# A change to a kernel

A Trainium2 kernel in raw Bass. Each change is traced through the code before it is run; then its result is given, and at the end why.

## The inputs

From the reference program:

~~~python
D_MODEL = 2048
BATCH = 1
SEQ = 256
DEPTH = 1
HEAD_DIM = 128
A_HEADS = 12
DILATED_PATTERNS = ((128, 1), (512, 4), (2048, 16))
B_HEADS = 8
M_HEADS = 4
M_HEAD_DIM = 256
MEM_LEN = 256
A_WIDTH = A_HEADS * HEAD_DIM
B_WIDTH = B_HEADS * HEAD_DIM
M_WIDTH = M_HEADS * M_HEAD_DIM
N_BRANCH = 3
BLK = 128
REL_BUCKETS = 32
REL_MAX_DIST = 2048
EPS = 1e-6
IN_WIDTHS = (A_WIDTH, A_WIDTH, A_WIDTH, A_WIDTH,
             B_WIDTH, B_WIDTH, B_WIDTH, B_WIDTH, B_HEADS,
             M_WIDTH, M_WIDTH, N_BRANCH * D_MODEL)
IN_COLS = 4 * A_WIDTH + 4 * B_WIDTH + B_HEADS + 2 * M_WIDTH + N_BRANCH * D_MODEL
kernel_name = "hybrid_gated_dilated_fox_memory_block"
_drawn_inputs = setup_inputs
def setup_inputs(seed: int = 0) -> dict:
    key = jax.random.key(seed)
    ks = jax.random.split(key, 20)
    f32 = jnp.float32
    def gain(k, shape):
        return 1.0 + 0.02 * jax.random.normal(k, shape, f32)
    return {
        "x": jax.random.normal(ks[0], (BATCH, SEQ, D_MODEL), f32),
        "mem": jax.random.normal(ks[1], (BATCH, MEM_LEN, D_MODEL), f32),
        "norm_g": gain(ks[2], (DEPTH, D_MODEL)),
        "mem_norm_g": gain(ks[3], (DEPTH, D_MODEL)),
        "w_in": jax.random.normal(ks[4], (DEPTH, D_MODEL, IN_COLS), f32) * D_MODEL ** -0.5,
        "b_forget": jnp.linspace(2.0, 6.0, B_HEADS, dtype=f32)[None]
                    + 0.1 * jax.random.normal(ks[5], (DEPTH, B_HEADS), f32),
        "b_gate": 0.02 * jax.random.normal(ks[6], (DEPTH, N_BRANCH, D_MODEL), f32),
        "rel_bias": 0.1 * jax.random.normal(ks[7], (REL_BUCKETS, A_HEADS), f32),
        "q_norm_a": gain(ks[8], (DEPTH, HEAD_DIM)),
        "k_norm_a": gain(ks[9], (DEPTH, HEAD_DIM)),
        "q_norm_b": gain(ks[10], (DEPTH, HEAD_DIM)),
        "k_norm_b": gain(ks[11], (DEPTH, HEAD_DIM)),
        "q_norm_m": gain(ks[12], (DEPTH, M_HEAD_DIM)),
        "k_norm_m": gain(ks[13], (DEPTH, M_HEAD_DIM)),
        "w_mem_kv": jax.random.normal(ks[14], (DEPTH, D_MODEL, 2 * M_WIDTH), f32) * D_MODEL ** -0.5,
        "w_proj_a": jax.random.normal(ks[15], (DEPTH, A_WIDTH, D_MODEL), f32) * A_WIDTH ** -0.5,
        "w_proj_b": jax.random.normal(ks[16], (DEPTH, B_WIDTH, D_MODEL), f32) * B_WIDTH ** -0.5,
        "w_proj_m": jax.random.normal(ks[17], (DEPTH, M_WIDTH, D_MODEL), f32) * M_WIDTH ** -0.5,
        "w_out": jax.random.normal(ks[18], (DEPTH, D_MODEL, D_MODEL), f32) * D_MODEL ** -0.5,
    }
def setup_inputs(seed=0):
    import zlib
    import numpy as np
    out = dict(_drawn_inputs(seed))
    spreads = {}
    factors = {'norm_g': 8.0,
     'mem_norm_g': 8.0,
     'b_gate': 8.0,
     'rel_bias': 8.0,
     'q_norm_a': 8.0,
     'k_norm_a': 8.0,
     'q_norm_b': 8.0,
     'k_norm_b': 8.0,
     'q_norm_m': 8.0,
     'k_norm_m': 8.0}
    for name, (base, spread) in spreads.items():
        noise = np.random.default_rng([zlib.crc32(name.encode()), seed]).standard_normal(out[name].shape)
        drawn = base * np.exp(spread * noise) if base else spread * noise
        out[name] = __import__('jax').numpy.asarray(drawn.astype(out[name].dtype))
    for name, factor in factors.items():
        out[name] = (out[name] * factor).astype(out[name].dtype)
    return out
~~~

## The kernel

This version passes the check below. Parts that the changes do not touch are left out, as marked.

~~~python
import math
import numpy as np
import concourse.bass as bass
from concourse import mybir
from concourse.alu_op_type import AluOpType as ALU
F32 = mybir.dt.float32
F32R = mybir.dt.float32r
ACT = mybir.ActivationFunctionType
AX = mybir.AxisListType
P = 128
D = 2048
S = 256
TT = S // P
KT = D // P
CW = 512
A_HEADS, B_HEADS, M_HEADS, HD, MD = 12, 8, 4, 128, 256
# ... lines 17 to 27 left out
UK = 2
RING = 4
CU = KT // UK
BODY_U = 4 * CU
PROJ_K = (MW // P, AW // P, BW // P)
MERGE_U = 3 * CU + sum(PROJ_K) // UK
M_GROUPS = MW // CW
A_GROUPS = AW // CW
B_GROUPS = BW // CW
AB_GROUPS = A_GROUPS + B_GROUPS
GROUPS = M_GROUPS + AB_GROUPS
LAST_M = M_GROUPS
NCH = D // CW
OZ_M, OZ_A, OZ_B = 0, PROJ_K[0], PROJ_K[0] + PROJ_K[1]
SEG = 3 * P
S_SCORES = 1
S_PV = 14
U_Z = (2, 3)
U_LOGITS = (3, 5)
U_PROBS = (4, 6)
U_OZ = (17, 18)
U_SQ = (10, 18)
U_NORM = (13, 21)
U_TURN = (15, 23)
U_SCALE = 22
U_BIAS = 28
U_CROW = (27, 28)
U_FORGET = (30, 31)
L_TURN = (11, 15)
U_PROBT = 9
U_PCOPY = 14
L_PROBT = 8
L_OZT = 13
L_MERGEDT = 6
U_OZT = 19
U_QSPLIT, U_KSPLIT, U_VSPLIT, U_PSPLIT = 24, 29, 30, 15
M_LATER = 3
# ... lines 65 to 70 stand in the diff
U_LAST_MIX, U_LAST_TURN, L_LAST_TURN, U_LAST_SPLIT = (1, 2), 3, 5, (9, 10)
OUT_RUNS = ((0, 0, 12), (1, 0, 12), (0, 12, KT), (1, 12, KT), (2, 0, KT), (3, 0, KT))
OUT_UNITS = [(n, k) for n, k0, k1 in OUT_RUNS for k in range(k0, k1, UK)]
OUT_END = [max(s for s, (m, _) in enumerate(OUT_UNITS) if m == n) + 1 for n in range(D // CW)]
U_RESULT = ((15, 15), (18, 19), (26, 27))
U_STORE = (18, 21, 29)
U_V = (27, 28)
U_GATHER = (14, 17)
U_GATHER_LATER = ((8, 11), (13, 16))
def last_use(slot, n):
    return max(x for x in range(n) if x % RING == slot)
def fixed(n, value):
    return isinstance(n, int) and n == value
def hybrid_block(nc, x, mem, norm_g, mem_norm_g, w_in, b_forget, b_gate, rel_bias,
                 q_norm_a, k_norm_a, q_norm_b, k_norm_b, q_norm_m, k_norm_m,
                 w_mem_kv, w_proj_a, w_proj_b, w_proj_m, w_out, consts, onehot, out):
    def sb(name, shape, dt=F32):
        return nc.alloc_sbuf_tensor(name, shape, dt)
    hT = [sb("hT_hi", [P, KT, S], F32R), sb("hT_lo", [P, KT, S], F32R)]
    mT = [sb("mT_hi", [P, KT, S], F32R), sb("mT_lo", [P, KT, S], F32R)]
    ozT = [sb("ozT_hi", [P, sum(PROJ_K), S], F32R), sb("ozT_lo", [P, sum(PROJ_K), S], F32R)]
    raw = sb("w_raw", [P, RING, LK, CW])
    whi = sb("w_hi", [P, RING, UK, CW], F32R)
    wlo = sb("w_lo", [P, RING, UK, CW], F32R)
# ... lines 95 to 97 left out
    qT = part(0, 1024).rearrange("p (t b s) -> p t b s", t=TT, b=4)
    kT = part(1024, 1024).rearrange("p (i t b s) -> p t b i s", i=4, t=TT, b=4)
# ... lines 100 to 102 left out
    probs = part(5120, 4 * SEG).rearrange("p (h c) -> p h c", h=4)
    probs_m = part(5120, 1024).rearrange("p (h t c) -> p h t c", h=2, t=TT)
    bias = part(5120 + 4 * SEG, 4 * SEG).rearrange("p (h c) -> p h c", h=4)
    squares32 = part(5120 + 4 * SEG, 1024)
    prob_blocks = {"m": 4 * TT, "ab": 4 * 3}
    prob_flat = {k: part(5120, n * P) for k, n in prob_blocks.items()}
    prob_squares = {k: part(5120 + 4 * SEG, n * P) for k, n in prob_blocks.items()}
    prob_blocks["last"], prob_flat["last"], prob_squares["last"] = 4 * 3, prob_flat["ab"], part(0, 4 * SEG)
# ... lines 111 to 118 left out
    late_q = [m[:, 0:2].rearrange("p k s -> p (k s)") for m in mT]
    late_k = [m[:, 4:8].rearrange("p k s -> p (k s)") for m in mT]
# ... lines 121 to 124 left out
    fbT = part(7936, S)[0:2 * B_HEADS]
    cT = part(7936, S)[0:B_HEADS]
    gates = [part(at, 1024).rearrange("p (t c) -> p t c", t=TT) for at in (4096, 1024, 2048)]
    merged, product = silz, qn
    gate_b = part(5120 + 4 * SEG, 3 * CW).rearrange("p (i c) -> p i c", i=3)
    res = [part(0, 1024), part(1024, 1024), part(5120, 1024), part(5120 + 4 * SEG, 1024)]
    res = [r.rearrange("p (t c) -> p t c", t=TT) for r in res]
    cst = sb("cst", [P, P + S + S])
    ident = cst[:, 0:P]
    tri = cst[:, P:P + S]
    causal = cst[:, P + S:P + 2 * S]
    oh = sb("oh", [33, SEG])
# ... lines 137 to 164 left out
    rel_dram = nc.dram_tensor("rel_by_distance", (A_HEADS, SEG), F32, kind="Internal").ap()
    crow_dram = nc.dram_tensor("forget_sums", (B_HEADS, S), F32, kind="Internal").ap()
    bias_dram = nc.dram_tensor("bias_tiles", (AB_GROUPS, P, 4, SEG), F32, kind="Internal").ap()
# ... lines 168 to 172 left out
    acc = [[nc.alloc_psum_tensor(f"acc{c}{t}", [P, CW], F32) for t in range(TT)] for c in range(2)]
    side = [nc.alloc_psum_tensor(f"side{i}", [P, CW], F32) for i in range(4)]
    x_banks = side + acc[1] + side[0:2]
    def x_bank(k):
        return (acc[1][0] if k == 1 else x_banks[k // 2])[:, k % 2 * S:k % 2 * S + S]
    sem = nc.alloc_semaphore
    load_in = [sem(f"load_in{i}") for i in range(RING)]
    x_in = [sem(f"x_in{i}") for i in range(len(U_X))]
    first_tile_in, first_half_in = [sem(f"first_tile_in{i}") for i in range(UK)], sem("first_half_in")
# ... lines 182 to 185 left out
    tail_done = sem("tail_done")
    chunk_taken = sem("chunk_taken")
# ... lines 188 to 203 left out
    res_in, out_sem = sem("res_in"), sem("out_sem")
# ... lines 205 to 210 left out
    out_v = out.rearrange("b (t p) d -> (b p) t d", p=P)
# ... lines 212 to 218 left out
    def body_chunks(kind, b):
        if kind == "m":
            return [(w_in_v[:, :, M0:], b * CW), (w_kv_v, b * CW), (w_kv_v[:, :, MW:], b * CW),
                    (w_in_v[:, :, M0 + MW:], b * CW)]
        if kind == "a":
            return [(w_in_v[:, :, i * AW:], b * CW) for i in range(4)]
        return [(w_in_v[:, :, B0 + i * BW - A_GROUPS * CW:], b * CW) for i in range(4)]
    def x_cols(b):
        return slice(X_COLS[b], X_COLS[b + 1])
    block = nc.Block()
    with block as block:
        @block.sync
        def _(sp):
            sp.dma_start(ident, consts[:, 0:P]).then_inc(ident_in, 16)
            sp.dma_start(gx_rows, norm_g.rearrange("l (k p) -> (l k) p", p=P)).then_inc(g_in, 16)
            def load(view, col, k, slot):
                sp.dma_start(raw[:, slot], view[:, k:k + LK, bass.ds(col, CW)]).then_inc(load_in[slot], 16)
            def mem_half(i):
                cols = slice(i * D // 2, (i + 1) * D // 2)
                sp.dma_start(mem_sb[:, :, cols], mem_v[:, :, cols]).then_inc(mem_in[i], 16)
            def sp_x(b):
                sp.dma_start(x_sb[:, :, x_cols(b)], x_v[:, :, x_cols(b)]).then_inc(x_in[b], 16)
            def loads(chunks, u0, before, beside=None):
                i = 0
                for view, col, tiles in chunks:
                    for k in range(0, tiles, LK):
                        slot = i % RING
                        if i >= RING:
                            sp.wait_ge(lo_done, u0 + 2 * (i - RING) + 2)
                        elif before is not None:
                            sp.wait_ge(lo_done, u0 + 2 * (last_use(slot, before) - before) + 2)
                        if before is None and i == 0:
                            for j in range(UK):
                                sp.dma_start(raw[:, 0, j], view[:, j, bass.ds(col, CW)]).then_inc(first_tile_in[j], 16)
                                if j == 0:
                                    sp_x(1)
                            sp.dma_start(raw[:, 0, UK:], view[:, UK:LK, bass.ds(col, CW)]).then_inc(load_in[0], 16)
                            sp_x(2)
                        elif before is None and i == 1:
                            sp.dma_start(raw[:, 1, 0:UK], view[:, k:k + UK, bass.ds(col, CW)])\
                              .then_inc(first_half_in, 16)
                            sp.dma_start(raw[:, 1, UK:], view[:, k + UK:k + LK, bass.ds(col, CW)])\
# ... lines 261 to 275 left out
            def spread(dram, tile, signal):
                for i in range(4):
                    rows = slice(32 * i, 32 * i + 32)
# ... lines 279 to 361 left out
            def merge(n, first, u0, before):
                c = (n - first) * CW
                views = [(w_in_v[:, :, G0 + i * D:], KT) for i in (2, 0, 1)]
                views += [(w_pm, PROJ_K[0]), (w_pa, PROJ_K[1]), (w_pb, PROJ_K[2])]
                def beside(i):
                    if fixed(n, 0):
                        prob_turn("last", GROUPS - 1, i)
                        oz_turn(GROUPS - 1, i)
                    else:
                        merged_turn(n - 1, i)
                loads([(w[:, :, first * CW:], c, tiles) for w, tiles in views], u0, before, beside)
            m0 = GROUPS * BODY_U
            merge(0, 0, m0, 2 * CU)
            with sp.Fori(1, NCH) as n:
                merge(n, 1, m0 + n * MERGE_U, MERGE_U // 2)
            def last_turn(i):
                if i == L_LAST_TURN:
                    sp.wait_ge(m_turned, NCH)
                    spread(turn_dram[2], last_squares, m_out)
                if i == L_LAST_TURN + 1:
                    sp.wait_ge(m_out, 64 * NCH)
                    gather(part(3 * 1024, 1024), turn_dram[2], m_in)
            loads([(w_o[:, k0:k1], n * CW, k1 - k0) for n, k0, k1 in OUT_RUNS], m0 + NCH * MERGE_U, MERGE_U // 2,
                  last_turn)
        @block.gpsimd
        def _(pool):
# ... lines 388 to 390 left out
            with nc.allow_non_contiguous_dma(reason="vectors of a few hundred words, once"):
                for i, (g, w) in enumerate(((q_norm_a, 1), (k_norm_a, 1), (q_norm_b, 1), (k_norm_b, 1),
# ... lines 393 to 418 left out
            with pool.Fori(2 * M_GROUPS + 2, 2 * GROUPS) as i:
# ... lines 420 to 422 left out
        def _(act):
            def hi(u0, s, lc, before=BODY_U):
                ld = s // 2
                slot = ld % RING
                if fixed(u0, 0) and s == 0:
                    for j in range(UK):
                        token_hi(j)
                        act.wait_ge(first_tile_in[j], 16)
                        act.activation(whi[:, 0, j], raw[:, 0, j], ACT.Copy)\
# ... lines 432 to 435 left out
                else:
                    act.wait_ge(load_in[slot], 16 * lc[slot] + 16 * (ld // RING + 1))
                if s >= RING:
                    act.wait_ge(unit_used, u0 + s - RING + 1)
                elif not fixed(u0, 0):
                    act.wait_ge(unit_used, u0 + last_use(s, before) - before + 1)
                act.activation(whi[:, s % RING], raw[:, slot, UK * (s % 2):UK * (s % 2) + UK], ACT.Copy)\
# ... lines 443 to 451 left out
            def gather_bias(g, piece):
                c0, n, d0 = ((0, 2 * P, 0), (P, P, 2 * P))[piece]
                src = bass.AP(rel_dram.tensor, g * 4 * SEG + P - 1 + c0, [[SEG, 4], [-1, P], [1, n]])
                act.dma_start(bias_dram[g, :, :, d0:d0 + n].rearrange("p h c -> h p c"), src).then_inc(bias_out, 16)
            def beside_first(s):
                for i, (u, c0, n) in enumerate(U_SUMX[0]):
# ... lines 458 to 471 left out
                if s in U_MEM_SPLIT:
# ... lines 473 to 477 left out
                    for b in (n % 2 * 2, n % 2 * 2 + 1):
                        k = 4 * c + b
                        o = act.activation(mT[0][:, k].rearrange("p (i u) -> p i u", i=4), landed[:, b], ACT.Copy,
# ... lines 481 to 488 left out
                if s == 11:
                    act.wait_ge(pre["dvec"], 1)
                    act.activation(dvec, side[2][0:A_HEADS, 0:SEG], ACT.Copy).then_inc(pre["dvec_sb"], 1)
# ... lines 492 to 503 left out
            def beside_second(s):
                if s in U_CROW:
# ... lines 506 to 509 left out
                    act.dma_start((probs, bias)[i][:, :, 0:S], rows.to_broadcast([P, 4, S]))\
# ... lines 511 to 516 left out
            def square(kind, w, c, norm, t):
# ... lines 518 to 525 left out
                act.activation(qn[:, t], acc[w][t][:], ACT.Square, scale=rsx[:, r:r + 1]).then_inc(squares, 1)
            def z_post(g, t):
# ... lines 528 to 533 left out
                act.activation(silz[:, t], acc[1][t][:], ACT.Tanh, scale=hrx[:, t:t + 1]).then_inc(z_tanh, 1)
# ... lines 535 to 552 left out
            def exps(kind, a, step):
                act.wait_ge(logits_done, 2 * a + step + 1)
                if kind == "m":
# ... lines 556 to 558 left out
                    for t in range(TT):
                        i = 2 * step + t
                        o = act.activation(probs_m[:, step, t], side[step][:, t * S:(t + 1) * S], ACT.Exp,
                                           bias=rmin[:, i:i + 1], scale=-1.0, accum_out=den[:, i:i + 1])
                else:
                    for h in (2 * step, 2 * step + 1):
# ... lines 565 to 583 left out
            def split_qkv(g, s):
# ... lines 585 to 591 left out
                if s == U_VSPLIT:
                    act.wait_ge(chunk_taken, 8 * g + 6)
# ... lines 594 to 605 left out
            def body(kind, g, b, lc, attn):
                u0 = g * BODY_U
                for s in range(BODY_U):
# ... lines 609 to 611 left out
                    hi(u0, s, lc)
# ... lines 613 to 646 left out
            per = 2 * CU // RING
# ... lines 648 to 654 left out
            m0 = GROUPS * BODY_U
            base = [GROUPS * per] * 4
            merge_l = [len(range(s, MERGE_U // 2, RING)) for s in range(RING)]
            def merged_split(n, t):
                act.wait_ge(m_in, 16 * n + 16)
                act.wait_ge(unit_used, (LAST_M + 1) * BODY_U)
                dst = mT[0][:, bass.ds(4 * n, 4), t * P:(t + 1) * P].rearrange("p b (i s) -> p b i s", i=4)
                act.activation(dst, oz_landed[:, t], ACT.Copy).then_inc(m_hi, 1)
            def merge(n, attn):
                lc = [base[s] + n * merge_l[s] for s in range(RING)]
                for s in range(MERGE_U):
                    hi(m0 + n * MERGE_U, s, lc, BODY_U if attn else MERGE_U)
# ... lines 667 to 672 left out
                    if s == 7:
                        if attn:
                            act.wait_ge(logits_done, 2 * GROUPS)
                            for i, src in enumerate((2, 0, 1)):
                                act.dma_start(gate_b[:, i], b_gate[0, src:src + 1, 0:CW].to_broadcast([P, CW]))\
                                   .then_inc(gb_in, 16)
                        else:
                            act.wait_ge(chunk_taken, 2 * (4 * GROUPS + 6 * n))
                            for i, src in enumerate((2, 0, 1)):
                                act.dma_start(gate_b[:, i], b_gate[0, src:src + 1, bass.ds(n * CW, CW)]
                                              .to_broadcast([P, CW])).then_inc(gb_in, 16)
                    for i in range(3):
                        for t in range(TT):
                            if s == 8 * i + 11 + t:
                                act.wait_ge(chunk_taken, 2 * (4 * GROUPS + 6 * n) + 2 * i + t + 1)
                                act.activation(gates[i][:, t], gates[i][:, t], ACT.Tanh, scale=0.5)\
                                   .then_inc(gate_tanh, 1)
            merge(0, ("ab", GROUPS - 1, OZ_A + 4 * (AB_GROUPS - 1)))
            with act.Fori(1, NCH) as n:
                merge(n, None)
            lc = [base[s] + NCH * merge_l[s] for s in range(RING)]
            u0 = m0 + NCH * MERGE_U
            act.wait_ge(chunk_taken, 2 * (4 * GROUPS + 6 * NCH - 1))
            for n in range(NCH):
                act.dma_start(res[n], x_c[:, :, n * CW:(n + 1) * CW]).then_inc(res_in, 16)
            for s in range(NCH * CU):
                hi(u0, s, lc, MERGE_U)
                if s in U_LAST_SPLIT:
                    merged_split(NCH - 1, U_LAST_SPLIT.index(s))
                if s in U_STORE:
# ... lines 703 to 712 stand in the diff
                if fixed(u0, 0) and s == 0:
                    for j in range(UK):
                        token_lo(j)
                        dve.wait_ge(*((hi_done, 1) if j else (pre["w_hi"], 1)))
                        dve.tensor_tensor(wlo[:, 0, j], raw[:, 0, j], whi[:, 0, j].bitcast(F32), ALU.subtract)\
                           .then_inc(lo_done if j else pre["w_lo"], 1)
                    return
                dve.wait_ge(hi_done, u0 + s + 1)
                dve.tensor_tensor(wlo[:, s % RING], raw[:, (s // 2) % RING, UK * (s % 2):UK * (s % 2) + UK],
                                  whi[:, s % RING].bitcast(F32), ALU.subtract).then_inc(lo_done, 1)
            def chain(name, n, ins):
                ins.then_inc(pre[name], 1)
                dve.wait_ge(pre[name], n)
            def token_squares(i, c0, n):
                dve.wait_ge(pre["xT"], (c0 + n) // 256)
                xr = x_sb[:, 1, c0:c0 + n]
                dve.tensor_tensor_reduce(out=xr, in0=xr, in1=xr, scale=1.0, scalar=0.0, op0=ALU.mult,
                                         op1=ALU.add, accum_out=sqx[:, 1, i:i + 1]).then_inc(pre["sumx1"], 1)
            def token_lo(k):
                dve.wait_ge(pre["gx"], 1)
                dve.wait_ge(pre["x_hi"], k + 1 if k < 2 else k // 2 * 2 + 2)
                dve.scalar_tensor_tensor(hT[1][:, k], x_bank(k), gx[:, k:k + 1], hT[0][:, k].bitcast(F32),
                                         ALU.mult, ALU.subtract).then_inc(pre["x_lo"], 1)
            def norm_sums(g, norm, kind):
# ... lines 737 to 741 left out
                dve.tensor_scalar(ms[:, 0:2 * heads], ss[:, 0:2 * heads], 1.0 / dim, EPS, ALU.mult, ALU.add)\
                   .then_inc(means, 1)
            def normalise(kind, norm, w, t):
# ... lines 745 to 750 left out
                dve.scalar_tensor_tensor(qn[:, t].rearrange("p (h d) -> p h d", d=dim),
                                         acc[w][t][:].rearrange("p (h d) -> p h d", d=dim), rsx[:, x:x + 1], r,
                                         ALU.mult, ALU.mult).then_inc(chunk_taken, 1)
            def turn(g, norm, w):
                dve.wait_ge(chunk_taken, 8 * g + 2 * w + 2)
# ... lines 756 to 765 left out
            def silu(g, t):
                dve.wait_ge(z_tanh, 2 * g + t + 1)
                dve.scalar_tensor_tensor(silz[:, t], silz[:, t], 1.0, acc[1][t][:], ALU.add, ALU.mult)\
                   .then_inc(chunk_taken, 1)
            def logits(kind, a, step):
                dve.wait_ge(scores_done, 2 * a + step + 1)
                if kind == "m":
                    dve.tensor_reduce(rmin[:, 2 * step:2 * step + 2], side[step][:].rearrange("p (t c) -> p t c", t=TT),
# ... lines 774 to 782 left out
                dve.memset(spare[:, step:step + 1], 0.0)
                for h in (2 * step, 2 * step + 1):
                    for i, c0, n in ((2 * h, 0, 2 * P), (2 * h + 1, 2 * P, P)):
                        o = dve.tensor_tensor_reduce(out=probs[:, h, c0:c0 + n], in0=side[h][:, c0:c0 + n],
                                                     in1=bias[:, h, c0:c0 + n], scale=1.0, scalar=3e38,
                                                     op0=ALU.add, op1=ALU.min, accum_out=rmin[:, i:i + 1])
                o.then_inc(logits_done, 1)
            def turn_probs(kind, a):
# ... lines 791 to 793 left out
                elif fixed(a, GROUPS - 1):
                    dve.wait_ge(scores_done, 2 * GROUPS)
# ... lines 796 to 802 left out
            def half_inverse(kind, a):
# ... lines 804 to 807 left out
                for t in range(TT):
                    first = t if kind == "m" else 1 - t
                    o = dve.tensor_scalar(rden[:, first:n:2], inv[:, first:n:2], hrx[:, t:t + 1], None, ALU.mult)
                o.then_inc(rden_done, 1)
            def gate_output(kind, a, step):
                dve.wait_ge(pv_done, 2 * a + step + 1)
                dve.wait_ge(rden_done, a + 1)
                dve.wait_ge(chunk_taken, 8 * a + 8)
                for j in range(2):
                    for t in range(TT):
                        if kind == "m":
                            if j:
                                continue
                            i, c0, n, ps = 2 * step + t, step * MD, MD, side[step][:, t * MD:(t + 1) * MD]
                        else:
                            h = 2 * step + j
                            i, c0, n = 2 * h + 1 - t, h * HD, HD
                            ps = side[step][:, j * S + t * P:j * S + (t + 1) * P]
                        o = dve.scalar_tensor_tensor(silz[:, t, c0:c0 + n], ps, rden[:, i:i + 1],
                                                     silz[:, t, c0:c0 + n], ALU.mult, ALU.mult)
# ... lines 828 to 834 left out
            def split_oz(k0, a, t):
                dve.wait_ge(oz_hi, 2 * a + t + 1)
                hi, lo = (o[:, bass.ds(k0, 4), t * P:(t + 1) * P].rearrange("p b (i s) -> p b i s", i=4) for o in ozT)
                dve.tensor_tensor(lo, oz_landed[:, t], hi.bitcast(F32), ALU.subtract).then_inc(oz_lo, 1)
            def attention(kind, a, k0, s):
                if s in U_LOGITS:
                    logits(kind, a, U_LOGITS.index(s))
                if s == U_PROBT:
                    turn_probs("last" if fixed(a, GROUPS - 1) else kind, a)
                if s == U_PCOPY:
                    order_probs("last" if fixed(a, GROUPS - 1) else kind, a)
# ... lines 846 to 876 left out
            def forget_bias(i):
                tile = (probs, bias)[i]
                for h in range(4):
                    hh = 4 * i + h
                    o = dve.scalar_tensor_tensor(tile[:, h, 2 * P:], tile[:, h, 0:P], ccol[:, 0, hh:hh + 1],
                                                 causal[:, P:], ALU.subtract, ALU.add)
                o.then_inc(pre["fbias"], 1)
                dve.wait_ge(pre["fbias"], 2 * i + 1)
                for h in range(4):
                    hh = 4 * i + h
                    o = dve.scalar_tensor_tensor(tile[:, h, 0:2 * P], tile[:, h, 0:2 * P], ccol[:, 1, hh:hh + 1],
                                                 causal[:, 0:2 * P], ALU.subtract, ALU.add)
                o.then_inc(pre["fbias"], 1)
            def mem_turn(c):
# ... lines 891 to 893 left out
                cols = slice(c * 512, (c + 1) * 512)
                for t in range(TT):
                    o = dve.transpose(mem_squares.rearrange("p (j b t s) -> p t b j s", j=4, b=4, t=TT)[:, t],
                                      mem_sb[:, t, cols].rearrange("p (b j s) -> p b j s", b=4, j=4))
                o.then_inc(pre["mem_turned"], 1)
            def beside_first(s):
                for i, (u, c0, n) in enumerate(U_SUMX[1]):
                    if s == u:
                        token_squares(i, c0, n)
                if s == 8:
# ... lines 904 to 907 left out
                    dve.tensor_scalar(msx[:, 0:2], ssx[:, 0:2], 1.0 / D, EPS, ALU.mult, ALU.add)\
                       .then_inc(pre["meanx"], 1)
                    dve.wait_ge(small_in, 16 * 9)
                    for i in range(AB_GROUPS):
                        c = 0 if i < A_GROUPS else 2
                        dve.scalar_tensor_tensor(gq[:, i:i + 1], gains[:, c:c + 1], -HD ** -0.5,
                                                 gains[:, c + 1:c + 2], ALU.mult, ALU.mult)
                    dve.scalar_tensor_tensor(gq[:, AB_GROUPS:], gains[:, 4:6], -MD ** -0.5, gains[:, 6:8],
                                             ALU.mult, ALU.mult).then_inc(pre["gains"], 1)
                if s == 13:
                    dve.wait_ge(pre["summ"], TT)
                    dve.tensor_scalar(msx[:, 2:4], ssx[:, 2:4], 1.0 / D, EPS, ALU.mult, ALU.add)\
                       .then_inc(pre["meanm"], 1)
                if s == 13:
                    dve.wait_ge(pre["rootx"], 1)
                    dve.tensor_scalar(hrx[:], rsx[:, 0:2], 0.5, None, ALU.mult).then_inc(pre["halfx"], 1)
# ... lines 924 to 928 left out
                if s in U_MEM_SPLIT:
# ... lines 930 to 933 left out
                    for b in (n % 2 * 2, n % 2 * 2 + 1):
                        k = 4 * c + b
                        hi, lo_ = (m[:, k].rearrange("p (i u) -> p i u", i=4) for m in mT)
                        o = dve.scalar_tensor_tensor(lo_, landed[:, b], gm[:, k:k + 1], hi.bitcast(F32),
                                                     ALU.mult, ALU.subtract)
                    o.then_inc(pre["mT_lo"], 1)
                if s == 14:
                    dve.wait_ge(pre["fbT"], 1)
                    dve.tensor_copy(fbT, side[0][0:2 * B_HEADS, 0:S]).then_inc(pre["fbT_sb"], 1)
                if s == 16:
                    dve.wait_ge(pre["fb"], 1)
                    both = side[1][:, 0:TT * 2 * B_HEADS].rearrange("p (t w h) -> p t w h", t=TT, w=2)
                    for t in range(TT):
                        o = dve.scalar_tensor_tensor(ls[1][:, t], both[:, t, 1], rsx[:, t:t + 1], bf[:],
                                                     ALU.mult, ALU.add)
                    chain("vb", 1, o)
                    for t in range(TT):
                        o = dve.scalar_tensor_tensor(ls[0][:, t], both[:, t, 0], rsx[:, t:t + 1], ls[1][:, t],
                                                     ALU.mult, ALU.add)
                    chain("v0", 1, o)
                    chain("v1", 1, dve.tensor_scalar(ls[1][:], ls[0][:], -1.0, None, ALU.mult))
                    dve.tensor_tensor(ls[2][:], ls[0][:], ls[1][:], ALU.min).then_inc(pre["vneg"], 1)
                if s == 18:
                    dve.wait_ge(pre["e"], 1)
                    dve.tensor_scalar(ls[4][:], ls[3][:], 1.0, None, ALU.add).then_inc(pre["u"], 1)
                if s == 20:
                    dve.wait_ge(pre["ln"], 1)
                    chain("log1p", 1, dve.tensor_scalar(ls[1][:], ls[4][:], -1.0, None, ALU.add))
                    chain("log1p", 2, dve.tensor_tensor(ls[2][:], ls[3][:], ls[1][:], ALU.subtract))
                    chain("log1p", 3, dve.reciprocal(ls[6][:], ls[4][:]))
                    chain("log1p", 4, dve.tensor_tensor(ls[1][:], ls[2][:], ls[6][:], ALU.mult))
                    chain("log1p", 5, dve.tensor_tensor(ls[2][:], ls[1][:], ls[5][:], ALU.add))
# ... lines 966 to 968 left out
                if s == 23:
                    dve.wait_ge(pre["ccol"], 1)
                    dve.tensor_copy(ccol[:].rearrange("p t h -> p (t h)"), side[0][:, 0:TT * B_HEADS])\
                       .then_inc(pre["ccol_sb"], 1)
                    dve.tensor_copy(cT, side[1][0:B_HEADS, 0:S]).then_inc(pre["crow_sb"], 1)
# ... lines 974 to 980 left out
            def body(kind, g, attn, b=None):
                u0 = g * BODY_U
                for s in range(BODY_U):
# ... lines 984 to 986 left out
                    lo(u0, s)
# ... lines 988 to 1013 left out
                    if s in U_V:
# ... lines 1015 to 1021 left out
                        dve.tensor_scalar(v_sb[:, t], acc[0][t][:], rsx[:, r:r + 1], None, ALU.mult)\
                           .then_inc(chunk_taken, 1)
            dve.wait_ge(pre["gxT"], 1)
            dve.tensor_copy(gx[:], acc[0][1][:, 0:KT])
            dve.tensor_copy(gm[:], acc[0][1][:, KT:2 * KT]).then_inc(pre["gx"], 1)
# ... lines 1027 to 1032 left out
            m0 = GROUPS * BODY_U
            c0 = 4 * GROUPS
            def mix_last(n, t, c):
# ... lines 1036 to 1038 left out
                dve.scalar_tensor_tensor(product[:, t], gates[2][:, t], 1.0, acc[1][t][:], ALU.add, ALU.mult)\
                   .then_inc(chunk_taken, 1)
                dve.wait_ge(chunk_taken, 2 * c + t + 1)
                dve.tensor_tensor(merged[:, t], merged[:, t], product[:, t], ALU.add).then_inc(mixed, 1)
            def turn_merged(n, squares):
                dve.wait_ge(mixed, 4 * n + 4)
                dve.wait_ge(oz_out, 64 * GROUPS)
                dve.transpose(squares.rearrange("p (j n s) -> p n j s", j=4, s=32),
                              merged.rearrange("p t (b j s) -> p (t b) j s", b=4, j=4)).then_inc(m_turned, 1)
            def merged_split(n, t):
                dve.wait_ge(m_hi, 2 * n + t + 1)
                hi, lo = (o[:, bass.ds(4 * n, 4), t * P:(t + 1) * P].rearrange("p b (i s) -> p b i s", i=4) for o in mT)
                dve.tensor_tensor(lo, oz_landed[:, t], hi.bitcast(F32), ALU.subtract).then_inc(m_lo, 1)
            def merge(n, attn):
                u0, c = m0 + n * MERGE_U, c0 + 6 * n
                for s in range(MERGE_U):
                    lo(u0, s)
# ... lines 1056 to 1067 left out
                    for i in range(3):
                        for t in range(TT):
                            if s == 8 * i + 10 + t:
                                dve.wait_ge(unit_used, u0 + (i + 1) * CU)
                                dve.wait_ge(gb_in, 48 * n + 48)
                                if attn:
                                    dve.wait_ge(scores_done if i < 2 else pv_done, 2 * GROUPS)
                                dve.scalar_tensor_tensor(gates[i][:, t], acc[i % 2][t][:], rsx[:, t:t + 1],
                                                         gate_b[:, i], ALU.mult, ALU.add)\
                                   .then_inc(chunk_taken, 1)
                    if s in (30, 31):
                        t = s - 30
                        dve.wait_ge(unit_used, u0 + 3 * CU + PROJ_K[0] // UK)
                        dve.wait_ge(gate_tanh, 6 * n + 2)
                        if attn:
                            dve.wait_ge(oz_lo, 2 * GROUPS)
                        else:
                            dve.wait_ge(m_lo, 2 * n)
                        dve.scalar_tensor_tensor(merged[:, t], gates[0][:, t], 1.0, acc[1][t][:],
                                                 ALU.add, ALU.mult).then_inc(chunk_taken, 1)
                    if s in (36, 37):
                        t = s - 36
                        dve.wait_ge(unit_used, u0 + MERGE_U - PROJ_K[2] // UK)
                        dve.wait_ge(gate_tanh, 6 * n + 4)
                        dve.scalar_tensor_tensor(product[:, t], gates[1][:, t], 1.0, acc[0][t][:],
                                                 ALU.add, ALU.mult).then_inc(chunk_taken, 1)
                        dve.wait_ge(chunk_taken, 2 * c + 9 + t)
                        dve.tensor_tensor(merged[:, t], merged[:, t], product[:, t], ALU.add).then_inc(mixed, 1)
            merge(0, ("ab", GROUPS - 1, OZ_A + 4 * (AB_GROUPS - 1)))
            with dve.Fori(1, NCH) as n:
# ... lines 1098 to 1111 stand in the diff
                    mix_last(NCH - 1, U_LAST_MIX.index(s), c - 1)
                if s == U_LAST_TURN:
                    turn_merged(NCH - 1, last_squares)
                if s in U_LAST_SPLIT:
                    merged_split(NCH - 1, U_LAST_SPLIT.index(s))
                for n, at in enumerate(U_RESULT):
# ... lines 1118 to 1133 stand in the diff
                for j in range(UK):
                    if isinstance(u0, int) and u0 + s == 0:
                        pe.wait_ge(*((lo_done, 1) if j else (pre["w_lo"], 1)))
                    if isinstance(u0, int) and u0 + s < CU:
                        pe.wait_ge(pre["x_lo"], k + j + 1)
                    for t in range(TT):
                        o = passes(s, x_pair, k, j, t, banks, first, last)
                o.then_inc(unit_used, 1)
            def chunk_free(c):
                pe.wait_ge(chunk_taken, 2 * c - 2)
            def scores(kind, a, step):
                pe.wait_ge(mq_lo, a + 1)
                pe.wait_ge(mk_lo, a + 1)
                pe.wait_ge(q_scaled, a + 1)
                pe.wait_ge(kT_in, 16 * a + 16)
                if fixed(a, 0):
                    pe.wait_ge(pre["crow_sb"], 1)
                else:
                    pe.wait_ge(oz_done, 2 * a)
                if kind == "m":
                    q2 = [q.rearrange("p (t b s) -> p t b s", t=TT, b=4) for q in split_q]
                    k2 = [k.rearrange("p (i t b s) -> p t b i s", i=4, t=TT, b=4) for k in split_k]
                    for t in range(TT):
                        for i in range(2):
                            for n, (x, y) in enumerate(((0, 0), (0, 1), (1, 0))):
                                o = pe.matmul(side[step][:, t * S:(t + 1) * S], q2[x][:, t, 2 * step + i],
                                              k2[y][:, :, 2 * step + i], start=i + n == 0, stop=i * n == 2)
                else:
# ... lines 1162 to 1171 stand in the diff
                pe.wait_ge(chunk_taken, 8 * a + 6)
                bank = side[step]
                if kind == "m":
                    pe.wait_ge(mp_lo, a)
                    pe.wait_ge(mv_lo, a)
                    p2 = [p.rearrange("p (h t c) -> p h t c", h=2, t=TT) for p in split_p]
                    v2 = [v.rearrange("p (t c) -> p t c", t=TT) for v in split_v]
                    for t in range(TT):
                        for k in range(TT):
                            for n, (x, y) in enumerate(((0, 0), (0, 1), (1, 0))):
                                o = pe.matmul(bank[:, t * MD:(t + 1) * MD], p2[x][:, step, t, k * P:(k + 1) * P],
                                              v2[y][:, k, step * MD:(step + 1) * MD], start=k + n == 0,
                                              stop=k * n == 2)
                else:
                    for j in range(2):
                        h = 2 * step + j
                        cols = slice(h * HD, (h + 1) * HD)
                        pe.matmul(bank[:, j * S + P:(j + 1) * S], probs[:, h, 0:P], v_sb[:, 0, cols],
                                  start=True, stop=False)
                        pe.matmul(bank[:, j * S + P:(j + 1) * S], probs[:, h, P:2 * P], v_sb[:, 1, cols],
                                  start=False, stop=True)
                        o = pe.matmul(bank[:, j * S:j * S + P], probs[:, h, 2 * P:], v_sb[:, 0, cols],
# ... lines 1194 to 1212 left out
            def keep_clock(n):
                for _ in range(n):
                    pe.transpose(acc[0][0][:, 0:P], ident, ident)
# ... lines 1216 to 1218 left out
            pe.transpose(acc[0][1][:, 0:KT], gx_rows, ident[0:KT, 0:KT])
            pe.transpose(acc[0][1][:, KT:2 * KT], gm_rows, ident[0:KT, 0:KT]).then_inc(pre["gxT"], 1)
# ... lines 1221 to 1225 left out
            def beside_first(s):
                if s in U_X:
                    tokens_T(U_X.index(s))
                if s == 12:
                    pe.wait_ge(pre["x_lo"], KT)
                    pe.wait_ge(pre["wf_lo"], 1)
                    for k in range(KT):
                        pe.matmul(side[0][0:2 * B_HEADS, 0:S], wf_both[:, k], hT[0][:, k], start=k == 0, stop=False,
                                  skip_group_check=True)
                        o = pe.matmul(side[0][0:B_HEADS, 0:S], wf_hi[:, k], hT[1][:, k], start=False,
                                      stop=k == KT - 1, skip_group_check=True)
                    o.then_inc(pre["fbT"], 1)
                if s == 9:
# ... lines 1239 to 1241 left out
                    pe.matmul(side[2][0:A_HEADS, 0:SEG], rel[:], oh[:], start=True, stop=True)\
                      .then_inc(pre["dvec"], 1)
                if s == 15:
                    pe.wait_ge(pre["fbT_sb"], 1)
                    for t in range(TT):
                        o = pe.transpose(side[1][:, 2 * t * B_HEADS:2 * (t + 1) * B_HEADS],
# ... lines 1248 to 1250 left out
                if s == 22:
                    pe.wait_ge(cst_in, 16)
                    pe.wait_ge(pre["lf"], 1)
                    pe.matmul(side[0][:, 0:B_HEADS], tri[:, 0:P], ls[7][:, 0], start=True, stop=True)
                    pe.matmul(side[0][:, B_HEADS:2 * B_HEADS], tri[:, P:S], ls[7][:, 0], start=True, stop=False)
                    pe.matmul(side[0][:, B_HEADS:2 * B_HEADS], tri[:, 0:P], ls[7][:, 1], start=False, stop=True)
                    pe.matmul(side[1][0:B_HEADS, 0:S], ls[7][:, 0], tri, start=True, stop=False)
                    pe.matmul(side[1][0:B_HEADS, P:S], ls[7][:, 1], tri[:, 0:P], start=False, stop=True)\
                      .then_inc(pre["ccol"], 1)
            def body(kind, g, attn):
                u0 = g * BODY_U
                for s in range(BODY_U):
# ... lines 1263 to 1269 left out
                    x_pair = hT
                    if kind == "m" and w in (1, 2):
                        x_pair = mT
                        if fixed(g, 1) and s == CU:
                            pe.wait_ge(pre["mT_lo"], 8)
                    unit(u0, s, x_pair, UK * (s % CU), acc[w % 2], s % CU == 0, s % CU == CU - 1)
# ... lines 1276 to 1281 left out
            m0 = GROUPS * BODY_U
            c0 = 4 * GROUPS
            def merge(n, attn):
                u0, c = m0 + n * MERGE_U, c0 + 6 * n
                s = 0
                chunks = [(hT, 0, KT)] * 3 + [(ozT, OZ_M, PROJ_K[0]), (ozT, OZ_A, PROJ_K[1]), (ozT, OZ_B, PROJ_K[2])]
                for w, (pair, k0, tiles) in enumerate(chunks):
                    chunk_free(c + w)
                    for k in range(0, tiles, UK):
                        if attn:
                            attention(*attn, s)
                            if w >= 3 and k == 0:
                                pe.wait_ge(oz_lo, 2 * (LAST_M + 1, M_GROUPS + A_GROUPS, GROUPS)[w - 3])
                        unit(u0, s, pair, k0 + k, acc[w % 2], k == 0, k == tiles - UK)
                        s += 1
            merge(0, ("ab", GROUPS - 1, OZ_A + 4 * (AB_GROUPS - 1)))
            with pe.Fori(1, NCH) as n:
                merge(n, None)
            u0, c = m0 + NCH * MERGE_U, c0 + 6 * NCH
            for s, (n, k) in enumerate(OUT_UNITS):
                if k == 0:
                    chunk_free(c + n)
                if (n, k) == (0, 12):
                    pe.wait_ge(m_lo, 2 * NCH)
                if s < NCH * CU - 1:
# ... lines 1307 to 1315 stand in the diff
def shape_constants():
    p, c = np.arange(P)[:, None], np.arange(2 * P)[None, :]
    causal = np.where(c - P > p, MASKED, 0.0)
    consts = np.concatenate([np.eye(P), (c >= p) * 1.0, causal], axis=1).astype(np.float32)
    exact, buckets, far = 16, 32, 2048
    onehot = np.zeros((33, SEG), np.float32)
    for j in range(SEG):
        d = 2 * P - 1 - j
        inside = (0 <= d <= 128) + (d >= 0 and d % 4 == 0 and d <= 512) + (d >= 0 and d % 16 == 0 and d <= 2048)
        if not inside:
            onehot[32, j] = MASKED
            continue
        large = exact + int(np.float32(np.log(np.float32(max(d, 1)) / np.float32(exact))
                                       / np.float32(math.log(far / exact))) * np.float32(buckets - exact))
        onehot[d if d < exact else min(large, buckets - 1), j] = -1.0
        onehot[32, j] = -math.log(inside)
    return consts, onehot
def kernel(**inputs):
    import numpy as _np
    import concourse.bacc as _bacc
    from concourse import mybir as _mybir
# ... lines 1337 to 1345 left out
    out = nc.dram_tensor("out_dram", (1, S, D), F32, kind="ExternalOutput").ap()
# ... lines 1347 to 1349 left out
~~~

## The check

Each version is built for the chip and then run in the instruction-level simulator with its race detector on. The run must end, and the outputs must be finite and agree with the reference within bounds. A version can fail by a data race, a semaphore race, a deadlock, NaN or inf, wrong values, a read of memory that it has not written, or a refusal by the build. The simulator fills memory that was never written with NaN and refuses most reads of bytes that still belong to an earlier tile.

## Change 1, to the kernel above

~~~diff
--- before.py
+++ after.py
@@ -65,6 +65,7 @@
 U_SPLIT = (26, 27)
 U_MERGEDT = 4
 U_MERGED_SPLIT = (13, 14)
+LAST_PARTS = ((0, slice(0, CW)), (1, slice(0, CW // 2)), (1, slice(CW // 2, CW)))
 U_MEM_TURN = (8, 11, 14, 17)
 U_MEM_SPLIT = (20, 21, 24, 25, 26, 27, 30, 31)
 U_MEM_SQ = (11, 12)
@@ -703,10 +704,10 @@
                     n = U_STORE.index(s)
                     act.wait_ge(chunk_taken, 2 * (4 * GROUPS + 6 * NCH + n + 1))
                     act.dma_start(out_v[:, :, n * CW:(n + 1) * CW], res[n]).then_inc(out_sem, 16)
-            for t in range(TT):
-                act.wait_ge(chunk_taken, 2 * (4 * GROUPS + 6 * NCH + NCH - 1) + t + 1)
-                act.dma_start(out_v[:, t, (NCH - 1) * CW:], res[NCH - 1][:, t]).then_inc(out_sem, 16)
-            act.wait_ge(out_sem, 16 * (NCH + 1))
+            for i, (t, cols) in enumerate(LAST_PARTS):
+                act.wait_ge(chunk_taken, 2 * (4 * GROUPS + 6 * NCH + NCH - 1) + i + 1)
+                act.dma_start(out_v[:, t, (NCH - 1) * CW:][:, cols], res[NCH - 1][:, t, cols]).then_inc(out_sem, 16)
+            act.wait_ge(out_sem, 16 * (NCH - 1 + len(LAST_PARTS)))
         @block.vector
         def _(dve):
             def lo(u0, s):
@@ -1098,14 +1099,12 @@
                 merge(n, None)
             u0 = m0 + NCH * MERGE_U
             c = c0 + 6 * NCH
-            def result(n, t):
+            def result(n, t, cols=slice(0, CW)):
                 if n < NCH - 1:
                     dve.wait_ge(unit_used, u0 + OUT_END[n])
-                else:
-                    dve.wait_ge(tail_done, t + 1)
                 dve.wait_ge(res_in, 16 * NCH)
-                dve.scalar_tensor_tensor(res[n][:, t], acc[n % 2][t][:], 0.5, res[n][:, t], ALU.mult, ALU.add)\
-                   .then_inc(chunk_taken, 1)
+                dve.scalar_tensor_tensor(res[n][:, t, cols], acc[n % 2][t][:, cols], 0.5, res[n][:, t, cols],
+                                         ALU.mult, ALU.add).then_inc(chunk_taken, 1)
             for s in range(NCH * CU):
                 lo(u0, s)
                 if s in U_LAST_MIX:
@@ -1118,16 +1117,19 @@
                     for t in range(TT):
                         if s == at[t]:
                             result(n, t)
-            for t in range(TT):
-                result(NCH - 1, t)
+            for i, (t, cols) in enumerate(LAST_PARTS):
+                dve.wait_ge(tail_done, i + 1)
+                result(NCH - 1, t, cols)
         @block.tensor
         def _(pe):
-            def passes(s, x_pair, k, j, t, banks, first, last):
+            def passes(s, x_pair, k, j, t, banks, first, last, cols=slice(0, CW), skip=False):
                 tok = slice(t * P, (t + 1) * P)
                 hi, lo = x_pair[0][:, k + j, tok], x_pair[1][:, k + j, tok]
-                pe.matmul(banks[t][:], hi, whi[:, s % RING, j], start=first and j == 0, stop=False)
-                pe.matmul(banks[t][:], hi, wlo[:, s % RING, j], start=False, stop=False)
-                return pe.matmul(banks[t][:], lo, whi[:, s % RING, j], start=False, stop=last and j == UK - 1)
+                out_t = banks[t][:, cols]
+                pe.matmul(out_t, hi, whi[:, s % RING, j, cols], start=first and j == 0, stop=False, skip_group_check=skip)
+                pe.matmul(out_t, hi, wlo[:, s % RING, j, cols], start=False, stop=False, skip_group_check=skip)
+                return pe.matmul(out_t, lo, whi[:, s % RING, j, cols], start=False, stop=last and j == UK - 1,
+                                 skip_group_check=skip)
             def unit(u0, s, x_pair, k, banks, first, last):
                 if not fixed(u0 + s if isinstance(u0, int) else u0, 0):
                     pe.wait_ge(lo_done, u0 + s + 1)
@@ -1162,10 +1164,12 @@
                     q2 = [q.rearrange("p (b s) -> p b s", b=4) for q in (first_q if fixed(a, 0) else late_q)]
                     k2 = [k.rearrange("p (i t b s) -> p t b i s", i=4, t=TT, b=4)
                           for k in (first_k if fixed(a, 0) else late_k)]
+                    if step == 0:
+                        for h in range(4):
+                            pe.matmul(side[h][:, S:SEG], qT[:, 0, h], kT[:, 0, h], start=True, stop=True)
                     for h in (2 * step, 2 * step + 1):
                         for n, (x, y) in enumerate(((0, 0), (0, 1), (1, 0))):
-                            pe.matmul(side[h][:, 0:S], q2[x][:, h], k2[y][:, :, h], start=n == 0, stop=n == 2)
-                        o = pe.matmul(side[h][:, S:SEG], qT[:, 0, h], kT[:, 0, h], start=True, stop=True)
+                            o = pe.matmul(side[h][:, 0:S], q2[x][:, h], k2[y][:, :, h], start=n == 0, stop=n == 2)
                 o.then_inc(scores_done, 1)
             def pv(kind, a, step):
                 pe.wait_ge(probT_copied, 2 * a + step + 1)
@@ -1307,9 +1311,9 @@
                     unit(u0, s, mT, k, acc[n % 2], k == 0, k == KT - UK)
                     continue
                 pe.wait_ge(lo_done, u0 + s + 1)
-                for t in range(TT):
+                for t, cols in LAST_PARTS:
                     for j in range(UK):
-                        o = passes(s, mT, k, j, t, acc[n % 2], False, True)
+                        o = passes(s, mT, k, j, t, acc[n % 2], False, True, cols, cols.start > 0)
                     o.then_inc(tail_done, 1)
 _INS = ["x", "mem", "norm_g", "mem_norm_g", "w_in", "b_forget", "b_gate", "rel_bias", "q_norm_a", "k_norm_a",
         "q_norm_b", "k_norm_b", "q_norm_m", "k_norm_m", "w_mem_kv", "w_proj_a", "w_proj_b", "w_proj_m", "w_out"]
~~~

### Trace

1. The diff, hunk by hunk.
 - `LAST_PARTS`: three parts, being (t=0, columns 0:512), (t=1, 0:256) and (t=1, 256:512).
 - ACT tail: three stores instead of two. It touches `chunk_taken`, `out_sem` and `res[3]`.
 - DVE `result`: takes `cols`; the `tail_done` wait moves out to the caller.
 - DVE tail: loops over the parts, waits `tail_done >= i + 1`, reads `acc[1][t][:, cols]`.
 - PE `passes`: takes `cols` and `skip`.
 - PE `scores`: at step 0 the `S:SEG` block is written for all four heads (`side[0..3]`); the `0:S` groups follow.
 - PE last unit: loops over `LAST_PARTS`, with one `tail_done` increment for each.

2. ACT tail counts. NCH = 2048 // 512 = 4. The base is 2*(4*GROUPS + 6*4 + 3), which counts every chunk through n=2. The waits are base+1, +2 and +3, and DVE increments `chunk_taken` once per part, three times in all. Each store therefore follows its own part. Stores on `out_sem`: three from `U_STORE` plus three parts make 6*16 = 96, and the wait is 16*(3+3) = 96. The slice `out_v[:, t, 1536:][:, cols]` has 512 or 256 columns, matching `res[3][:, t, cols]`. These counts agree.

3. DVE `result` for n < 3. The default `cols` is 0:512, `unit_used` is still waited for, and the operands are the old ones. For n=3 the wait now stands in front of the call. `res_in` at 64 covers all four loads. The `res[3]` halves are disjoint, so the store of one half does not touch bytes that DVE writes for the next. Nothing is lost there.

4. `passes` under `unit`: `cols` is 0:512 and `skip` is False, so the matmuls are the same as before. In the last unit `first` is False, so no matmul has `start`. Each part runs j=0 and j=1, three matmuls each, and the products for t=1 are split by column. The halves of `whi`, `wlo` and the bank line up, so each output column gets all six products. The has_written bits set by earlier units are still set, so these matmuls add. The values are right. Part 1 puts `stop` on 256 of the bank's columns, and part 2 passes `skip_group_check=True`; the printed lines show no refusal there.

5. `scores`, first trip, a=0, in the non-m branch (`first_q if fixed(a, 0)` shows that group 0 goes there). Question: does writing `side[2]` and `side[3]` at step 0 hit an earlier user? Early on they hold token transposes (`x_banks`) and `dvec` in `side[2]`. PE itself waits `pre["x_lo"]` up to 16 in the first units. DVE's `x_lo` follows `x_hi`, so both readers of the transposes are finished. ACT copies `dvec` at s == 11 of group 0. Step 1 already wrote these banks under the very waits that step 0 has (`mq_lo`, `mk_lo`, `q_scaled`, `kT_in`, `crow_sb`), all of which come before the first matmul of step 0. The lines that increment `q_scaled` and the mq/mk semaphores are left out, but both steps wait for the same values, so step 0 has whatever order step 1 had from them.

6. `scores`, a middle trip such as a=4. The earlier reader of `side[2]` and `side[3]` is `logits(…, 3, 1)` on DVE. PE waits `oz_done >= 2*a` = 8 at step 0, which follows the gated outputs of group 3; those need PV, which needs the probabilities from both logits steps. The m groups and PV use only `side[0]` and `side[1]`. DVE's step-0 logits read banks 0 and 1 while PE step 1 writes banks 2 and 3, so no bank is shared.

7. Bits in the `scores` banks. In `side[2]` the closed block `S:SEG` (columns 256:384) is written first, and then `0:S` begins with `start=True`. By the Trainium skill's PSUM page, such a start clears bits over the whole bank, not data, and nothing accumulates onto 256:384 afterwards. The `0:S` group of three matmuls has no other start inside it in that bank, so its sum is whole. `scores_done` now sits on the last `0:S` matmul; by the TensorE page matmuls complete in program order, so the earlier block is covered. At the last group, `turn_probs` waits `scores_done` 2*GROUPS before reuse of the `qT` area, and every `qT` read comes earlier still. This hunk closes.

8. The last unit on PE against the DVE tail. n=3, so the banks are `acc[1][0]` and `acc[1][1]`, each [128, 512] fp32, exactly one 2 KiB bank.
 - PE: part 0 is 6 matmuls into `acc[1][0]`, then `tail_done`=1.
 - PE: part 1 is 6 matmuls into `acc[1][1][:, 0:256]`, then `tail_done`=2.
 - PE: part 2 is 6 matmuls into `acc[1][1][:, 256:512]`, then `tail_done`=3. No wait stands between parts 1 and 2: only `pe.wait_ge(lo_done, u0 + s + 1)` ahead of the loop.
 - DVE: i=0 waits for 1 and reads `acc[1][0]`; i=1 waits for 2 and reads `acc[1][1][:, 0:256]`; i=2 waits for 3.

9. Question: can DVE's i=1 read meet part 2's writes? `tail_done >= 2` orders DVE after part 1 only. The bytes are disjoint, 0:256 against 256:512, but the bank and all four quadrants are the same. The PSUM page says that a TensorE write and a VectorE read in one bank and quadrant at once raise a collision even at disjoint columns, and that guarding must be by bank. The old code did that: `tail_done` reached 2 only after all matmuls into `acc[1][1]`.

10. Does timing or another wait keep them apart? DVE's i=0 works on 512 columns from PSUM, about (120+512)/0.96 = 660 ns, beginning at `tail_done`=1. Part 1 is six 256-column matmuls, at least about 6*107 = 640 ns warm by the isolated-gap formula. Part 2 then lasts a similar time. DVE's i=1 therefore starts close to the beginning of part 2 and runs about 390 ns inside it. `res_in` was reached long before and delays nothing. No wait makes PE hold back part 2, and none makes DVE hold i=1 until `tail_done`=3.

11. The kernel elsewhere keeps engines apart by bank. `x_bank` sends k=1 to `acc[1][0]` instead of the second half of k=0's bank, and `token_lo` waits `x_hi` for both halves (`k // 2 * 2 + 2`). The split halves of `acc[1][1]` are the one place where that discipline is broken.

12. Weighing. Store counts, column arithmetic and the reordered scores hold. The fault met first is DVE reading columns 0:256 of `acc[1][1]` while PE accumulates columns 256:512 of that bank, with no semaphore between them, and overlap is expected on the ordinary schedule. The forecast is a race report of the PSUM bank kind in the last unit; the remaining doubt is whether disjoint columns of one bank are reported.

Verdict before the run: it fails with a data race (chance of passing: 13 in 100).

### Result

The version failed with a data race.

~~~text
PsumBankConflict: PSUM bank conflict (core 0): DVE READ(acc11) and the earlier PE WRITE(acc11) both use PSUM bank 3, partitions 0-31, and nothing orders them: the earlier instruction is PE instruction #5232 and engine DVE is only synchronized with PE instructions through #5226.
Prior Instruction I-8156 :  PE Matmult out=[dt.float32@acc11_set+256:[[512, 128], [1, 256]]] in=[dt.float32r@w_hi_set+3840:[[4096, 128], [1, 256]], dt.float32r@mT_lo_set+3968:[[4096, 128], [1, 128]]] start_tensor_calc=False stop_tensor_calc=True tile_size=(128, 128) tile_position=(0, 0)  update:S[tail_done]++1
Current Instruction I-3997 : DVE TensorScalarPtr wait:S[res_in]>=64 out=[dt.float32@group_set+7168:[[8192, 128], [1, 256]]] in=[dt.float32@acc11_set:[[512, 128], [1, 256]], 0.5, dt.float32@group_set+7168:[[8192, 128], [1, 256]]] op0=AluOpType.mult reverse0=False op1=AluOpType.add reverse1=False apply_transpose=False is_tensor_scalar_addr=False is_scalar_tensor_tensor=True is_tensor_tensor_scan=False negate_second_output=False  update:S[chunk_taken]++1
~~~

## Trying a fix

Steps 9 and 10 found this. Prior PE I-8156 (#5232) ends the third part at acc11_set+256; current DVE I-3997 reads acc11's first 256 columns, ordered only through #5226, six matmuls earlier. A repair can give the third part its own bank throughout chunk 3, keeping the early read.

~~~diff
--- before.py
+++ after.py
@@ -175,4 +175,5 @@
     side = [nc.alloc_psum_tensor(f"side{i}", [P, CW], F32) for i in range(4)]
     x_banks = side + acc[1] + side[0:2]
+    last_parts = [(t, cols, banks) for (t, cols), banks in zip(LAST_PARTS, (acc[1], acc[1], side))]
     def x_bank(k):
         return (acc[1][0] if k == 1 else x_banks[k // 2])[:, k % 2 * S:k % 2 * S + S]
@@ -1100,9 +1101,9 @@
             u0 = m0 + NCH * MERGE_U
             c = c0 + 6 * NCH
-            def result(n, t, cols=slice(0, CW)):
+            def result(n, t, cols=slice(0, CW), banks=None):
                 if n < NCH - 1:
                     dve.wait_ge(unit_used, u0 + OUT_END[n])
                 dve.wait_ge(res_in, 16 * NCH)
-                dve.scalar_tensor_tensor(res[n][:, t, cols], acc[n % 2][t][:, cols], 0.5, res[n][:, t, cols],
+                dve.scalar_tensor_tensor(res[n][:, t, cols], (banks or acc[n % 2])[t][:, cols], 0.5, res[n][:, t, cols],
                                          ALU.mult, ALU.add).then_inc(chunk_taken, 1)
             for s in range(NCH * CU):
@@ -1118,18 +1119,17 @@
                         if s == at[t]:
                             result(n, t)
-            for i, (t, cols) in enumerate(LAST_PARTS):
+            for i, (t, cols, banks) in enumerate(last_parts):
                 dve.wait_ge(tail_done, i + 1)
-                result(NCH - 1, t, cols)
+                result(NCH - 1, t, cols, banks)
         @block.tensor
         def _(pe):
-            def passes(s, x_pair, k, j, t, banks, first, last, cols=slice(0, CW), skip=False):
+            def passes(s, x_pair, k, j, t, banks, first, last, cols=slice(0, CW)):
                 tok = slice(t * P, (t + 1) * P)
                 hi, lo = x_pair[0][:, k + j, tok], x_pair[1][:, k + j, tok]
                 out_t = banks[t][:, cols]
-                pe.matmul(out_t, hi, whi[:, s % RING, j, cols], start=first and j == 0, stop=False, skip_group_check=skip)
-                pe.matmul(out_t, hi, wlo[:, s % RING, j, cols], start=False, stop=False, skip_group_check=skip)
-                return pe.matmul(out_t, lo, whi[:, s % RING, j, cols], start=False, stop=last and j == UK - 1,
-                                 skip_group_check=skip)
-            def unit(u0, s, x_pair, k, banks, first, last):
+                pe.matmul(out_t, hi, whi[:, s % RING, j, cols], start=first and j == 0, stop=False)
+                pe.matmul(out_t, hi, wlo[:, s % RING, j, cols], start=False, stop=False)
+                return pe.matmul(out_t, lo, whi[:, s % RING, j, cols], start=False, stop=last and j == UK - 1)
+            def unit(u0, s, x_pair, k, banks, first, last, parts=None):
                 if not fixed(u0 + s if isinstance(u0, int) else u0, 0):
                     pe.wait_ge(lo_done, u0 + s + 1)
@@ -1139,6 +1139,6 @@
                     if isinstance(u0, int) and u0 + s < CU:
                         pe.wait_ge(pre["x_lo"], k + j + 1)
-                    for t in range(TT):
-                        o = passes(s, x_pair, k, j, t, banks, first, last)
+                    for t, cols, part_banks in parts or [(t, slice(0, CW), banks) for t in range(TT)]:
+                        o = passes(s, x_pair, k, j, t, part_banks, first, last, cols)
                 o.then_inc(unit_used, 1)
             def chunk_free(c):
@@ -1309,10 +1309,10 @@
                     pe.wait_ge(m_lo, 2 * NCH)
                 if s < NCH * CU - 1:
-                    unit(u0, s, mT, k, acc[n % 2], k == 0, k == KT - UK)
+                    unit(u0, s, mT, k, acc[n % 2], k == 0, k == KT - UK, last_parts if n == NCH - 1 else None)
                     continue
                 pe.wait_ge(lo_done, u0 + s + 1)
-                for t, cols in LAST_PARTS:
+                for t, cols, banks in last_parts:
                     for j in range(UK):
-                        o = passes(s, mT, k, j, t, acc[n % 2], False, True, cols, cols.start > 0)
+                        o = passes(s, mT, k, j, t, banks, False, True, cols)
                     o.then_inc(tail_done, 1)
 _INS = ["x", "mem", "norm_g", "mem_norm_g", "w_in", "b_forget", "b_gate", "rel_bias", "q_norm_a", "k_norm_a",
~~~

All eight units of chunk 3 now build the third part in side[1], and DVE reads it there, so the second part's read shares no bank with later matmuls. Each bank has one group with its own start and stop. Counts are unchanged. The attention's uses of side[1] end before PE passes the oz_lo wait in the first merge. The remaining risk is a use of that bank in left-out lines, or a second fault hidden behind the first. Chance of passing: 90 in 100.

The patched version passed the check.

The run confirms that separate banks end the reported conflict, though the patched version was not run on a chip. The patch cures the fault and keeps the early read; it gives up `side[1]` during chunk 3 and adds six matmuls to each of that chunk's first seven units. The forecast's claim that the attention is finished with `side[1]` rests partly on left-out lines.

## Why change 1 failed

The deciding rule comes from the Trainium skill's PSUM page and the message: two engines must be ordered by bank and quadrant, not by address, so disjoint columns do not help.

Before the change, the loop over `range(TT)` finished every matmul into `acc[1][1]` before `tail_done` reached 2, and `result` waited for that value.

A chip would be at risk too: the page measures a matmul write beside a VectorE read at disjoint columns of one bank as `PSUM_COLLISION` with wrong data.

The trace in hindsight. Steps 8 and 9 decided it, and they hold.

Step 6 rests on the left-out increment of `oz_done`. Step 11's "the one place" reaches over left-out lines too.

The result settles step 12's doubt: disjoint columns of one bank are reported. Step 4's doubt about a refusal also closes for these matmuls, since the run reached the last of them, PE instruction #5232, in the simulator. The patched version no longer needs `skip_group_check` in `passes`, because each part has a bank of its own. The scores reorder of steps 5 to 7 stays in the patched version.

To carry over. When a change splits one PSUM bank's last accumulation into column parts so that VectorE can read early, check every matmul into the quadrants of that bank that the reader touches, not only the matmuls of its own columns. Each must be ordered before the read, or TensorE must wait for the read before it issues that matmul; otherwise the parts need separate banks.
